# A change to a kernel

A Trainium2 kernel in Tile for eight cores. Each change is traced through the code before it is run; then its result is given, and at the end why.

## The reference

~~~python
import jax, jax.numpy as jnp
from jax import lax
import numpy as np
D_MODEL = 1024
BATCH = 1
SEQ = 2048
DEPTH = 1
CHUNK = 64
Q_BLOCK = 2 * CHUNK
CONV_WIDTH = 31
D_CONV = D_MODEL // 2
SB_HEADS = 8
SB_HEAD_DIM = 64
D_SB = SB_HEADS * SB_HEAD_DIM
EPS = 1e-6
IN_SIZES = (2 * D_CONV, D_CONV, D_SB, D_SB, D_SB, D_SB, D_MODEL, D_MODEL)
D_IN = sum(IN_SIZES)
IN_SPLITS = tuple(int(i) for i in np.cumsum(IN_SIZES)[:-1])
kernel_name = "hybrid_conformer_conv_stickbreaking_gated"
def rms_norm(x, g):
    xf = x.astype(jnp.float32)
    y = xf * lax.rsqrt(jnp.mean(xf * xf, axis=-1, keepdims=True) + EPS)
    return (y * g.astype(jnp.float32)).astype(x.dtype)
def layer_norm(x, g, b):
    xf = x.astype(jnp.float32)
    mu = jnp.mean(xf, axis=-1, keepdims=True)
    xc = xf - mu
    var = jnp.mean(xc * xc, axis=-1, keepdims=True)
    y = xc * lax.rsqrt(var + EPS) * g.astype(jnp.float32) + b.astype(jnp.float32)
    return y.astype(x.dtype)
def conformer_conv_branch(glu_in, gate, w_dw, b_dw, ln_g, ln_b, w_proj):
    a, b = jnp.split(glu_in, 2, axis=-1)
    u = a * jax.nn.sigmoid(b)
    u = lax.conv_general_dilated(
        u, w_dw[:, None, :].astype(u.dtype), window_strides=(1,),
        padding=[(CONV_WIDTH - 1, 0)],
        dimension_numbers=("NWC", "WIO", "NWC"),
        feature_group_count=D_CONV) + b_dw
    u = layer_norm(u, ln_g, ln_b)
    u = jax.nn.silu(u) * jax.nn.silu(gate)
    return u @ w_proj
def stick_breaking_attention(q, k, v):
    scale = SB_HEAD_DIM ** -0.5
    seq = q.shape[1]
    outs = []
    for start in range(0, seq, Q_BLOCK):
        end = start + Q_BLOCK
        qb = q[:, start:end]
        kb = k[:, :end]
        vb = v[:, :end]
        z = jnp.einsum("bqhd,bkhd->bhqk", qb, kb,
                       preferred_element_type=jnp.float32) * scale
        t_idx = start + jnp.arange(Q_BLOCK)[:, None]
        s_idx = jnp.arange(end)[None, :]
        mask = s_idx < t_idx
        log_beta = jax.nn.log_sigmoid(z)
        log_1m_beta = jnp.where(mask, log_beta - z, 0.0)
        suffix = lax.cumsum(log_1m_beta, axis=3, reverse=True) - log_1m_beta
        weights = jnp.where(mask, jnp.exp(log_beta + suffix), 0.0)
        outs.append(jnp.einsum("bhqk,bkhd->bqhd", weights.astype(v.dtype), vb))
    return jnp.concatenate(outs, axis=1)
def head_rms_norm(x, g):
    xf = x.astype(jnp.float32)
    y = xf * lax.rsqrt(jnp.mean(xf * xf, axis=-1, keepdims=True) + EPS)
    return (y * g.astype(jnp.float32)).astype(x.dtype)
def setup_float32(seed: int = 0) -> dict:
    key = jax.random.key(0)
    ks = jax.random.split(key, 16)
    f32 = jnp.float32
    x = jax.random.normal(ks[0], (BATCH, SEQ, D_MODEL), f32)
    c = jax.random.normal(ks[1], (BATCH, D_MODEL), f32)
    w_ada = jax.random.normal(ks[2], (DEPTH, D_MODEL, 3 * D_MODEL), f32) * (0.1 * D_MODEL ** -0.5)
    b_small = 0.02 * jax.random.normal(ks[3], (DEPTH, 3 * D_MODEL), f32)
    b_ada = b_small + jnp.concatenate(
        [jnp.zeros((DEPTH, 2 * D_MODEL), f32), jnp.ones((DEPTH, D_MODEL), f32)], axis=-1)
    norm_g = 1.0 + 0.02 * jax.random.normal(ks[4], (DEPTH, D_MODEL), f32)
    w_in = jax.random.normal(ks[5], (DEPTH, D_MODEL, D_IN), f32) * D_MODEL ** -0.5
    q_gain = 1.0 + 0.02 * jax.random.normal(ks[6], (DEPTH, SB_HEAD_DIM), f32)
    k_gain = 1.0 + 0.02 * jax.random.normal(ks[7], (DEPTH, SB_HEAD_DIM), f32)
    w_dw = jax.random.normal(ks[8], (DEPTH, CONV_WIDTH, D_CONV), f32) * CONV_WIDTH ** -0.5
    b_dw = 0.02 * jax.random.normal(ks[9], (DEPTH, D_CONV), f32)
    ln_g = 1.0 + 0.02 * jax.random.normal(ks[10], (DEPTH, D_CONV), f32)
    ln_b = 0.02 * jax.random.normal(ks[11], (DEPTH, D_CONV), f32)
    w_conv_out = jax.random.normal(ks[12], (DEPTH, D_CONV, D_MODEL), f32) * D_CONV ** -0.5
    w_sb_out = jax.random.normal(ks[13], (DEPTH, D_SB, D_MODEL), f32) * D_SB ** -0.5
    w_out = jax.random.normal(ks[14], (DEPTH, D_MODEL, D_MODEL), f32) * D_MODEL ** -0.5
    return {"x": x, "c": c, "w_ada": w_ada, "b_ada": b_ada, "norm_g": norm_g, "w_in": w_in,
            "q_gain": q_gain, "k_gain": k_gain, "w_dw": w_dw, "b_dw": b_dw, "ln_g": ln_g,
            "ln_b": ln_b, "w_conv_out": w_conv_out, "w_sb_out": w_sb_out, "w_out": w_out}
def reference_float32(x, c, w_ada, b_ada, norm_g, w_in, q_gain, k_gain, w_dw, b_dw, ln_g, ln_b,
              w_conv_out, w_sb_out, w_out):
    bsz, seq, _ = x.shape
    c_act = jax.nn.silu(c)
    for l in range(DEPTH):
        mod = c_act @ w_ada[l] + b_ada[l]
        shift, scale, gate = jnp.split(mod[:, None, :], 3, axis=-1)
        h = rms_norm(x, norm_g[l]) * (1.0 + scale) + shift
        u = h @ w_in[l]
        glu_in, gate_a, q, k, v, gate_b, m_a, m_b = jnp.split(u, IN_SPLITS, axis=-1)
        y_a = conformer_conv_branch(glu_in, gate_a, w_dw[l], b_dw[l], ln_g[l], ln_b[l], w_conv_out[l])
        q = head_rms_norm(q.reshape(bsz, seq, SB_HEADS, SB_HEAD_DIM), q_gain[l])
        k = head_rms_norm(k.reshape(bsz, seq, SB_HEADS, SB_HEAD_DIM), k_gain[l])
        v = v.reshape(bsz, seq, SB_HEADS, SB_HEAD_DIM)
        o = stick_breaking_attention(q, k, v).reshape(bsz, seq, D_SB)
        y_b = (o * jax.nn.silu(gate_b)) @ w_sb_out[l]
        y = jax.nn.sigmoid(m_a) * y_a + jax.nn.sigmoid(m_b) * y_b
        x = x + gate * (y @ w_out[l])
    return x
_drawn_inputs = setup_float32
def setup_float32(seed=0):
    import zlib
    import numpy as np
    out = dict(_drawn_inputs(seed))
    spreads = {}
    factors = {'norm_g': 6.537, 'q_gain': 8.0, 'k_gain': 8.0, 'b_dw': 7.866, 'ln_g': 8.0, 'ln_b': 8.0}
    for name, (base, spread) in spreads.items():
        noise = np.random.default_rng([zlib.crc32(name.encode()), seed]).standard_normal(out[name].shape)
        drawn = base * np.exp(spread * noise) if base else spread * noise
        out[name] = __import__('jax').numpy.asarray(drawn.astype(out[name].dtype))
    for name, factor in factors.items():
        out[name] = (out[name] * factor).astype(out[name].dtype)
    return out
def setup_inputs():
    return {k: jnp.asarray(v).astype(jnp.bfloat16) for k, v in setup_float32(0).items()}
def reference(**inputs):
    out = reference_float32(**{k: v.astype(jnp.float32) for k, v in inputs.items()})
    return jax.tree.map(lambda v: v.astype(jnp.bfloat16), out)
~~~

## The kernel

This version passes the check below.

~~~python
import numpy as np
import ml_dtypes
from contextlib import ExitStack
import concourse.bass as bass
import concourse.tile as tile
from concourse import mybir
from concourse.replica_groups import get_cc_xor_peer_info
BF = mybir.dt.bfloat16
F32 = mybir.dt.float32
ACTF = mybir.ActivationFunctionType
ALU = mybir.AluOpType
AX = mybir.AxisListType
EPS = 1e-6
NC = 8
GROUPS = [list(range(NC))]
def input_shard_spec():
    cores = ("core_a", "core_b", "hbm")
    return {
        "w_ada": (None, None, cores),
        "b_ada": (None, cores),
    }
def _consts():
    eye = np.eye(128, dtype=np.float32)
    rev = eye[::-1].copy()
    a = np.arange(128)
    mask = np.where(a[None, :] > a[:, None], 0.0, -30000.0).astype(np.float32)
    ones = np.full((128, 128), 1.0 / 512, np.float32)
    return np.concatenate([eye, rev, mask, ones], axis=1).astype(ml_dtypes.bfloat16)
def kernel(tc, ins, outs):
    nc = tc.nc
    with ExitStack() as es:
        es.enter_context(tc.manual_schedule())
        _body(tc, nc, es, ins, outs[0])
def _body(tc, nc, es, ins, out):
    PE, ACT, DVE, POOL, SP = nc.tensor, nc.scalar, nc.vector, nc.gpsimd, nc.sync
    x32 = ins["x"][0].rearrange("(n h) d -> n h d", h=32)
    x128 = ins["x"][0].rearrange("(n h) d -> n h d", h=128)
    w_in = ins["w_in"][0].rearrange("(k p) n -> p k n", p=128)
    consts = nc.inline_tensor(_consts(), name="kconsts")
    eyef = nc.inline_tensor(np.eye(24, dtype=np.float32), name="keyef")
    flags = np.ones((NC, 128, 1), np.float32)
    flags[0] = 0.0
    flagt = nc.inline_tensor(flags, name="kflags")
    pw = es.enter_context(tc.sbuf_pool(name="pw", bufs=1))
    mm = es.enter_context(tc.psum_pool(name="mm", bufs=2))
    pa = es.enter_context(tc.sbuf_pool(name="pa", bufs=1))
    early = tc.sbuf_pool(name="early", bufs=1)
    pe_ = early.__enter__()
    p1 = tc.psum_pool(name="p1", bufs=1)
    pp = p1.__enter__()
    def load(dst, src, n=512):
        for c in range(0, src.shape[-1], n):
            SP.dma_start(out=dst[:, c : c + n], in_=src[:, c : c + n])
    cc = pe_.tile([128, 8], BF, name="cc")
    ACT.dma_start(out=cc[:], in_=ins["c"][0].rearrange("(p k) -> p k", k=8))
    wada = pe_.tile([128, 8, 384], BF, name="wada")
    wa = ins["w_ada"][0].rearrange("(p k) n -> p k n", k=8)
    for h in range(2):
        ACT.dma_start(out=wada[:, 4 * h : 4 * h + 4, :], in_=wa[:, 4 * h : 4 * h + 4, :])
    bada = pe_.tile([1, 384], BF, name="bada")
    POOL.dma_start(out=bada[:], in_=ins["b_ada"][:, :])
    kc = pw.tile([128, 512], BF, name="kc")
    POOL.dma_start(out=kc[:], in_=consts[:, :])
    eye = kc[:, 0:128]
    rev = kc[:, 128:256]
    maskb = kc[:, 256:384]
    on512 = kc[:, 384:512]
    ng = pe_.tile([8, 128], BF, name="ng")
    POOL.dma_start(out=ng[:], in_=ins["norm_g"][0].rearrange("(a b) -> a b", b=128))
    ef = pw.tile([24, 24], F32, name="ef")
    POOL.dma_start(out=ef[:], in_=eyef[:, :])
    wdwr = pe_.tile([31, 512], BF, name="wdwr")
    POOL.dma_start(out=wdwr[:], in_=ins["w_dw"][0])
    rows = pe_.tile([14, 128], BF, name="rows")
    POOL.dma_start(out=rows[12:13, 0:64], in_=ins["q_gain"][:, :])
    POOL.dma_start(out=rows[13:14, 0:64], in_=ins["k_gain"][:, :])
    pid = SP.partition_id()
    xt = pw.tile([128, 2, 1024], BF, name="xt")
    SP.dma_start(out=xt[:, 0, :], in_=x128[bass.ds(pid, 1), :, :].rearrange("a p d -> (a p) d"))
    SP.dma_start(out=xt[:, 1, :], in_=x128[bass.ds(pid + 8, 1), :, :].rearrange("a p d -> (a p) d"))
    wqkv = pw.tile([128, 8, 1536], BF, name="wqkv", tag="slotm")
    for k in range(2):
        load(wqkv[:, k, 0:1024], w_in[:, k, 1536:2560])
    epst = pw.tile([128, 1], F32, name="epst")
    DVE.memset(epst[:], EPS)
    zero = pw.tile([128, 1], F32, name="zero")
    DVE.memset(zero[:], 0.0)
    idle = pw.tile([128, 128], BF, name="idle")
    DVE.memset(idle[:], 0.0)
    def keep_warm(n):
        ps = mm.tile([128, 512], F32, name="warm_ps", tag="mm")
        for i in range(n):
            PE.matmul(ps[:], lhsT=idle[:], rhs=idle[:].unsqueeze(1).broadcast_to([128, 4, 128]), start=i == 0, stop=i == n - 1)
    keep_warm(6)
    ss = pe_.tile([128, 3], F32, name="ss")
    DVE.memset(ss[:], 1024.0)
    csg = pe_.tile([128, 8], F32, name="csg")
    ACT.activation(csg[:], cc[:], ACTF.Sigmoid)
    warm = pe_.tile([128, 1], F32, name="warm")
    ACT.activation(warm[:], epst[:], ACTF.Sqrt)
    cact = pe_.tile([128, 8], BF, name="cact")
    DVE.tensor_mul(cact[:], csg[:], cc[:])
    mod_ps = mm.tile([1, 384], F32, name="mod_ps", tag="mm")
    for k in range(8):
        PE.matmul(mod_ps[:], lhsT=cact[:, k : k + 1], rhs=wada[:, k, :], start=k == 0, stop=k == 7)
    modr = pe_.tile([1, 384], F32, name="modr")
    DVE.tensor_add(modr[:], mod_ps[:], bada[:])
    keep_warm(11)
    mod24 = pw.tile([24, 128], F32, name="mod24")
    with tc.collective(replica_groups=GROUPS, shared_outs=[mod24[:]], sems=1) as col:
        (sem,) = col.sems
        inc = col.remote_dma_broadcast_einops(
            mod24[:],
            modr[:].rearrange("o (j e) -> o j e", e=128),
            remote_sem=sem,
            repeat="R o j e -> S (R j o) e",
        )
        col.wait_inc(sem, inc, acquire=[mod24[:]])
    DVE.tensor_copy(wqkv[0:1, 2:8, 0:1].rearrange("p k o -> p (k o)"), modr[0:1, 0:6])
    for k in range(2, 8):
        load(wqkv[:, k, 0:1024], w_in[:, k, 1536:2560])
    xh = pe_.tile([64, 1024], BF, name="xh")
    SP.dma_start(
        out=xh[0:32, :], in_=x32[bass.ds((pid * 4 + 63) % 64, 1), :, :].rearrange("a p d -> (a p) d")
    )
    SP.dma_start(out=xh[32:64, :], in_=x32[bass.ds(pid * 4 + 31, 1), :, :].rearrange("a p d -> (a p) d"))
    flag = pw.tile([128, 1], F32, name="flag")
    SP.dma_start(out=flag[:], in_=flagt[bass.ds(pid, 1), :, :].rearrange("a p d -> (a p) d"))
    for k in range(8):
        load(wqkv[:, k, 1024:1536], w_in[:, k, 2560:3072])
    wglu = pw.tile([128, 8, 1024], BF, name="wglu", tag="slotg")
    for k in range(8):
        load(wglu[:, k, :], w_in[:, k, 0:1024])
    wgab = pw.tile([128, 8, 1024], BF, name="wgab", tag="sloth")
    wga = wgab[:, :, 0:512]
    wgb = wgab[:, :, 512:1024]
    for k in range(8):
        load(wga[:, k, :], w_in[:, k, 1024:1536])
    for k in range(8):
        load(wgb[:, k, :], w_in[:, k, 3072:3584])
    rcv = pw.tile([128, 8, 4, 128], BF, name="rcv")
    sq = pe_.tile([128, 1024], BF, name="sq")
    rs0 = pe_.tile([128, 3], F32, name="rs0")
    rs = pe_.tile([128, 3], F32, name="rs")
    dhi = pe_.tile([128, 3, 128], BF, name="dhi")
    dlo = pe_.tile([128, 3, 128], BF, name="dlo")
    def scale_diag(a):
        ACT.activation(rs0[:, a : a + 1], ss[:, a : a + 1], ACTF.Sqrt, scale=1.0 / 1024, bias=epst[:])
        DVE.reciprocal(rs[:, a : a + 1], rs0[:, a : a + 1])
        DVE.tensor_scalar(dhi[:, a, :], eye, rs[:, a : a + 1], None, op0=ALU.mult)
        DVE.scalar_tensor_tensor(dlo[:, a, :], eye, rs[:, a : a + 1], dhi[:, a, :], op0=ALU.mult, op1=ALU.subtract)
    sq2 = pe_.tile([128, 1024], BF, name="sq2")
    ACT.activation(sq[:], xt[:, 0, :], ACTF.Square, accum_out=ss[:, 0:1])
    DVE.scalar_tensor_tensor(
        sq2[:], xt[:, 1, :], 1.0, xt[:, 1, :], op0=ALU.mult, op1=ALU.mult, accum_out=ss[:, 1:2]
    )
    scale_diag(0)
    scale_diag(1)
    POOL.dma_start(out=rows[12:13, 64:128], in_=ins["q_gain"][:, :])
    POOL.dma_start(out=rows[13:14, 64:128], in_=ins["k_gain"][:, :])
    POOL.dma_start(out=rows[0:4, :], in_=ins["b_dw"][0].rearrange("(a b) -> a b", b=128))
    POOL.dma_start(out=rows[4:8, :], in_=ins["ln_g"][0].rearrange("(a b) -> a b", b=128))
    POOL.dma_start(out=rows[8:12, :], in_=ins["ln_b"][0].rearrange("(a b) -> a b", b=128))
    POOL.memset(rcv[64:128], 0.0)
    gps = mm.tile([128, 8], BF, name="gps", tag="mm")
    PE.transpose(gps[:], ng[:], eye[0:8, 0:8])
    ngc = pw.tile([128, 8], F32, name="ngc")
    DVE.tensor_copy(ngc[:], gps[:])
    hT = pw.tile([128, 8, 320], BF, name="hT")
    xps = [pp.tile([128, 2, 256], F32, name="xp", tag="x", bufs=4) for _ in range(4)]
    for q in range(4):
        for i in range(2):
            j = 2 * q + i
            for a in range(2):
                o_ = xps[q][:, i, 128 * a : 128 * a + 128]
                lw = xt[:, a, 128 * j : 128 * j + 128]
                PE.matmul(o_, lhsT=lw, rhs=dhi[:, a, :], start=True, stop=False)
                PE.matmul(o_, lhsT=lw, rhs=dlo[:, a, :], start=False, stop=True)
    mps = mm.tile([128, 24], F32, name="mps", tag="mm")
    PE.transpose(mps[:], mod24[:], ef[:])
    keep_warm(4)
    gs = pw.tile([128, 8], F32, name="gs")
    shf = pw.tile([128, 8], F32, name="shf")
    DVE.scalar_tensor_tensor(gs[:], mps[:, 8:16], 1.0, ngc[:], op0=ALU.add, op1=ALU.mult)
    DVE.tensor_copy(shf[:], mps[:, 0:8])
    def modulate(eng, o_, i_, j):
        if eng is DVE:
            DVE.tensor_scalar(o_, i_, gs[:, j : j + 1], shf[:, j : j + 1], op0=ALU.mult, op1=ALU.add)
        else:
            ACT.activation(o_, i_, ACTF.Identity, bias=shf[:, j : j + 1], scale=gs[:, j : j + 1])
    for j in range(8):
        modulate(
            (DVE, ACT)[j % 2],
            hT[:, j, :].rearrange("p (a c) -> p a c", a=2)[:, :, 32:160],
            xps[j // 2][:, j % 2, :].rearrange("p (a c) -> p a c", a=2),
            j,
        )
    ACT.activation(sq[0:64, :], xh[:], ACTF.Square, accum_out=ss[0:64, 2:3])
    scale_diag(2)
    def hrev(j):
        return hT[:, j, :].rearrange("p (a c) -> p a c", a=2)[:, :, 159:31:-1]
    def hone(j, a):
        return hT[:, j, 160 * a + 32 : 160 * a + 160]
    def hfwd(j):
        return hT[:, j, :].rearrange("p (a c) -> p a c", a=2)[:, :, 32:160]
    mhl = pw.tile([128, 2, 128], BF, name="mhl")
    DVE.memset(mhl[:], 0.0)
    DVE.tensor_copy(mhl[0:24, 0, :], mod24[:])
    DVE.tensor_sub(mhl[0:24, 1, :], mod24[:], mhl[0:24, 0, :])
    cols = pw.tile([128, 14], F32, name="cols")
    gain = pw.tile([128, 1], F32, name="gain")
    wdwT = pw.tile([128, 4, 31], F32, name="wdwT")
    wdwB = pw.tile([128, 4, 31], BF, name="wdwB")
    diags = {}
    def small_columns():
        rps = mm.tile([128, 14], BF, name="rps", tag="mm")
        PE.transpose(rps[:], rows[:], eye[0:14, 0:14])
        dps = mm.tile([128, 4, 32], BF, name="dps", tag="mm")
        for t in range(4):
            PE.transpose(dps[:, t, 0:31], wdwr[:, 128 * t : 128 * t + 128], eye[0:31, 0:31])
        DVE.tensor_copy(cols[:], rps[:])
        DVE.tensor_scalar(gain[:], cols[:, 12:13], cols[:, 13:14], 0.125, op0=ALU.mult, op1=ALU.mult)
        DVE.tensor_copy(wdwT[:], dps[:, :, 0:31])
        DVE.tensor_copy(wdwB[:], dps[:, :, 0:31])
    def build_diag(t, a=0, b=31):
        if a == 0:
            diags[t] = pa.tile([128, 31, 128], BF, name="diag", tag="diag", bufs=2)
        POOL.tensor_mul(
            diags[t][:, a:b, :],
            eye.unsqueeze(1).broadcast_to([128, b - a, 128]),
            wdwB[:, t, a:b].unsqueeze(2).broadcast_to([128, b - a, 128]),
        )
    snd = pe_.tile([64, 8, 4, 128], BF, name="snd")
    sndv = pe_.tile([64, 8, 2, 128], BF, name="sndv")
    rcvv = pw.tile([64, 8, 2, 128], BF, name="rcvv")
    def qk_mm(a, i):
        qk = pp.tile([128, 512], F32, name="qk", tag="x", bufs=4)
        for k in range(8):
            PE.matmul(qk[:], lhsT=hone(k, a), rhs=wqkv[:, k, 512 * i : 512 * i + 512], start=k == 0, stop=k == 7)
        sqk = pe_.tile([128, 512], F32, name="sqk", tag="sqk", bufs=2)
        ACT.activation(sqk[:], qk[:], ACTF.Square)
        s8 = pe_.tile([128, 8], F32, name="s8", tag="s8", bufs=2)
        DVE.tensor_reduce(s8[:], sqk[:].rearrange("p (h d) -> p h d", d=64), axis=AX.X, op=ALU.add)
        r8 = pe_.tile([128, 8], F32, name="r8", tag="r8", bufs=2)
        ACT.activation(r8[:], s8[:], ACTF.Sqrt, scale=1.0 / 64, bias=epst[:])
        i8 = pe_.tile([128, 8], F32, name="i8", tag="i8", bufs=2)
        DVE.reciprocal(i8[:], r8[:])
        qn = pe_.tile([128, 8, 64], BF, name="qn", tag="qn", bufs=3)
        DVE.tensor_mul(
            qn[:], qk[:].rearrange("p (h d) -> p h d", d=64), i8[:].unsqueeze(2).broadcast_to([128, 8, 64])
        )
        return qn
    def qk_tr(a, i, qn):
        tq = pp.tile([128, 4, 128], BF, name="tq", tag="t", bufs=2)
        for hp in range(4):
            PE.transpose(tq[:, hp, :], qn[:, 2 * hp : 2 * hp + 2, :].rearrange("p h d -> p (h d)"), rev)
        sv = snd[:, :, 2 * i + a, :].rearrange("p (m b) t -> p m b t", b=2)
        if i == 0:
            DVE.tensor_scalar(sv[:, :, 0, :], tq[0:64], gain[0:64, :], None, op0=ALU.mult)
            ACT.activation(sv[:, :, 1, :], tq[64:128], ACTF.Copy, scale=gain[64:128, :])
        else:
            DVE.tensor_copy(sv[:, :, 0, :], tq[0:64])
            ACT.copy(sv[:, :, 1, :], tq[64:128])
    vp = {}
    def v_half(hp, i):
        if i == 0:
            vp[hp] = mm.tile([128, 2, 256], F32, name="vps", tag="mm")
        vps = vp[hp]
        m = 2 * hp + i
        for k in range(8):
            PE.matmul(
                vps[:, i, :],
                lhsT=wqkv[:, k, 1024 + 128 * m : 1152 + 128 * m],
                rhs=hrev(k),
                start=k == 0,
                stop=k == 7,
            )
        if i == 1:
            sv = sndv[:, 4 * hp : 4 * hp + 4, :, :].rearrange("p (m a) c t -> p m a (c t)", a=2)
            DVE.tensor_copy(sv[:, :, 0, :], vps[0:64])
            ACT.copy(sv[:, :, 1, :], vps[64:128])
    def v_mm(hp):
        v_half(hp, 0)
        v_half(hp, 1)
    def halo_mm():
        hps = pp.tile([128, 8, 64], F32, name="hps", tag="x", bufs=4)
        for j in range(8):
            lw = xh[:, 128 * j : 128 * j + 128]
            PE.matmul(hps[:, j, :], lhsT=lw, rhs=dhi[0:64, 2, 0:64], start=True, stop=False)
            PE.matmul(hps[:, j, :], lhsT=lw, rhs=dlo[0:64, 2, 0:64], start=False, stop=True)
        return hps
    def halo_mod(hps):
        for j in range(8):
            halo_o = hT[:, j, :].rearrange("p (a c) -> p a c", a=2)[:, :, 0:32]
            modulate((DVE, ACT)[j % 2], halo_o, hps[:, j, :].rearrange("p (a c) -> p a c", a=2), j)
    q0 = qk_mm(0, 0)
    small_columns()
    q1 = qk_mm(0, 1)
    q2 = qk_mm(1, 0)
    qk_tr(0, 0, q0)
    q3 = qk_mm(1, 1)
    build_diag(0)
    build_diag(1)
    qk_tr(0, 1, q1)
    hps = halo_mm()
    v_mm(0)
    qk_tr(1, 0, q2)
    v_half(1, 0)
    qk_tr(1, 1, q3)
    halo_mod(hps)
    v_half(1, 1)
    f2 = "p r c t -> p r (c t)"
    with tc.collective(replica_groups=GROUPS, shared_outs=[rcv[0:64], rcvv[:]], sems=2) as col:
        for d_, s_, sem in ((rcv[0:64], snd[:], col.sems[0]), (rcvv[:], sndv[:], col.sems[1])):
            inc = col.remote_dma_broadcast_einops(
                d_.rearrange(f2), s_.rearrange(f2), remote_sem=sem, rearrange="R p S f -> S p R f"
            )
            col.wait_inc(sem, inc, acquire=[d_])
    wm = pw.tile([128, 8, 2048], BF, name="wm", tag="slotm")
    for c in range(4):
        for k in range(8):
            load(wm[:, k, 512 * c : 512 * c + 512], w_in[:, k, 3584 + 512 * c : 4096 + 512 * c])
    wco = pw.tile([128, 4, 1024], BF, name="wco")
    for k in range(4):
        load(wco[:, k, :], ins["w_conv_out"][0, 128 * k : 128 * k + 128, :])
    wsb = pw.tile([128, 4, 1024], BF, name="wsb")
    for k in range(4):
        load(wsb[:, k, :], ins["w_sb_out"][0, 128 * k : 128 * k + 128, :])
    p1.__exit__(None, None, None)
    early.__exit__(None, None, None)
    pl = es.enter_context(tc.sbuf_pool(name="pl", bufs=1))
    mm2 = es.enter_context(tc.psum_pool(name="mm2", bufs=1))
    zp = es.enter_context(tc.psum_pool(name="zp", bufs=2))
    tpp = es.enter_context(tc.psum_pool(name="tpp", bufs=2))
    op_ = es.enter_context(tc.psum_pool(name="op", bufs=1))
    turn = [0]
    def bank(shape, name):
        turn[0] = (turn[0] + 1) % 3
        if turn[0] == 2:
            return mm2.tile(shape, F32, name=name, tag="mm2")
        return mm.tile(shape, F32, name=name, tag="mm")
    u = pw.tile([128, 4, 320], BF, name="u")
    ga = pw.tile([128, 4, 256], BF, name="ga")
    gb = pw.tile([64, 8, 256], BF, name="gb")
    sm = pw.tile([128, 16, 256], BF, name="sm")
    yam = sm[:, 0:8, :]
    vsb = pa.tile([128, 16, 64], BF, name="vsb")
    def glu(t):
        b_ps = bank([128, 320], "b_ps")
        for k in range(8):
            PE.matmul(b_ps[:], lhsT=wglu[:, k, 512 + 128 * t : 640 + 128 * t], rhs=hT[:, k, :], start=k == 0, stop=k == 7)
            yield 320
        sg = pw.tile([128, 320], F32, name="sg", tag="sg", bufs=1)
        ACT.activation(sg[:], b_ps[:], ACTF.Sigmoid)
        a_ps = bank([128, 320], "a_ps")
        for k in range(8):
            PE.matmul(a_ps[:], lhsT=wglu[:, k, 128 * t : 128 * t + 128], rhs=hT[:, k, :], start=k == 0, stop=k == 7)
            yield 320
        DVE.tensor_mul(u[:, t, :], a_ps[:], sg[:])
        DVE.tensor_scalar(u[:, t, 0:32], u[:, t, 0:32], flag[:], None, op0=ALU.mult)
    def proj256(ps, w, c0):
        for k in range(8):
            PE.matmul(ps, lhsT=w[:, k, c0 : c0 + 128], rhs=hfwd(k), start=k == 0, stop=k == 7)
            yield 256
    def gate(w, hp, mid=()):
        g_ps = bank([128, 2, 256], "g_ps")
        for i in range(2):
            yield from proj256(g_ps[:, i, :], w, 256 * hp + 128 * i)
            if i == 0:
                for f, t in mid:
                    f(t)
        sg = pw.tile([128, 2, 256], F32, name="sgg", tag="sgg", bufs=1)
        ACT.activation(sg[:], g_ps[:], ACTF.Sigmoid)
        return g_ps, sg
    def gate_a(hp):
        g_ps, sg = yield from gate(wga, hp)
        DVE.tensor_mul(ga[:, 2 * hp : 2 * hp + 2, :], g_ps[:], sg[:])
    def gate_b(hp, mid=()):
        g_ps, sg = yield from gate(wgb, hp, mid)
        gv = gb[:, 4 * hp : 4 * hp + 4, :].rearrange("p (m a) t -> p m a t", a=2)
        DVE.tensor_mul(gv[:, :, 0, :], g_ps[0:64], sg[0:64])
        DVE.tensor_mul(gv[:, :, 1, :], g_ps[64:128], sg[64:128])
    def mgate(hp, mid=(), end=()):
        m_ps = bank([128, 2, 256], "m_ps")
        for i in range(2):
            yield from proj256(m_ps[:, i, :], wm, 256 * hp + 128 * i)
            if i == 0:
                for f, t in mid:
                    f(t)
        ACT.activation(sm[:, 2 * hp : 2 * hp + 2, :], m_ps[:], ACTF.Sigmoid)
        for f, t in end:
            f(t)
    uc = pl.tile([128, 4, 256], F32, name="uc")
    ucb = pl.tile([128, 4, 256], BF, name="ucb")
    def conv(t, n=31):
        c_ps = bank([128, 2, 128], "c_ps")
        uv = u[:, t, :].rearrange("p (a c) -> p a c", a=2)
        for j in range(n):
            PE.matmul(c_ps[:], lhsT=diags[t][:, j, :], rhs=uv[:, :, j + 2 : j + 130], start=j == 0, stop=j == n - 1)
            yield 256
        cv = c_ps[:].rearrange("p a c -> p (a c)")
        ACT.activation(uc[:, t, :], cv, ACTF.Identity, bias=cols[:, t : t + 1])
        if n == 31:
            ACT.activation(ucb[:, t, :], cv, ACTF.Identity, bias=cols[:, t : t + 1])
    def conv_dve(t, j0):
        uv = u[:, t, :].rearrange("p (a c) -> p a c", a=2)
        ucv = uc[:, t, :].rearrange("p (a c) -> p a c", a=2)
        for j in range(j0, 31):
            src = uv[:, :, j + 2 : j + 130]
            if j == 0:
                DVE.tensor_scalar(ucv, src, wdwT[:, t, 0:1], cols[:, t : t + 1], op0=ALU.mult, op1=ALU.add)
            else:
                DVE.scalar_tensor_tensor(ucv, src, wdwT[:, t, j : j + 1], ucv, op0=ALU.mult, op1=ALU.add)
            yield
    def conv_round(t):
        ACT.activation(ucb[:, t, :], uc[:, t, :], ACTF.Copy)
    u3 = pl.tile([128, 4, 256], BF, name="u3")
    xsq = pl.tile([128, 4, 256], BF, name="xsq")
    r1 = pl.tile([128, 256], F32, name="r1")
    lnp = {}
    def ln_mean():
        mean = bank([128, 256], "mean")
        for t in range(4):
            PE.matmul(mean[:], lhsT=on512, rhs=ucb[:, t, :], start=t == 0, stop=t == 3)
            yield 256
        for t in range(4):
            DVE.tensor_sub(uc[:, t, :], uc[:, t, :], mean[:])
    def ln_sq(t):
        ACT.activation(xsq[:, t, :], uc[:, t, :], ACTF.Square)
    def ln_var():
        var = bank([128, 256], "var")
        lnp[0] = var
        for t in range(4):
            PE.matmul(var[:], lhsT=on512, rhs=xsq[:, t, :], start=t == 0, stop=t == 3)
            yield 256
    def ln_std(_):
        ACT.activation(r1[:], lnp[0][:], ACTF.Sqrt, bias=epst[:])
    def ln_rec(_):
        DVE.reciprocal(r1[:], r1[:])
    sls = {}
    def ln_a(t):
        DVE.tensor_mul(uc[:, t, :], uc[:, t, :], r1[:])
    def ln_b(t):
        sl = pl.tile([128, 256], F32, name="sl", tag="sl", bufs=4)
        sls[t] = sl
        ACT.activation(sl[:], uc[:, t, :], ACTF.Sigmoid, scale=cols[:, 4 + t : 5 + t], bias=cols[:, 8 + t : 9 + t])
    def ln_c(t):
        sl = sls[t]
        DVE.tensor_scalar(
            uc[:, t, :], uc[:, t, :], cols[:, 4 + t : 5 + t], cols[:, 8 + t : 9 + t], op0=ALU.mult, op1=ALU.add
        )
        DVE.tensor_mul(sl[:], sl[:], ga[:, t, :])
        DVE.tensor_mul(u3[:, t, :], uc[:, t, :], sl[:])
    def ya(cp):
        y_ps = bank([128, 2, 256], "y_ps")
        for i in range(2):
            c0 = 256 * cp + 128 * i
            for k in range(4):
                PE.matmul(y_ps[:, i, :], lhsT=wco[:, k, c0 : c0 + 128], rhs=u3[:, k, :], start=k == 0, stop=k == 3)
                yield 256
        DVE.tensor_mul(yam[:, 2 * cp : 2 * cp + 2, :], y_ps[:], sm[:, 2 * cp : 2 * cp + 2, :])
    wo_ = {}
    def load_wo():
        wo = pw.tile([128, 8, 1024], BF, name="wo", tag="slotg")
        wo_[0] = wo
        for k in range(8):
            load(wo[:, k, :], ins["w_out"][0, 128 * k : 128 * k + 128, :])
    gbc = pl.tile([128, 1024], F32, name="gbc")
    def gate_bc():
        for q in range(2):
            g_ps = bank([128, 512], "gb_ps")
            for i in range(4):
                j = 16 + 4 * q + i
                for h in range(2):
                    PE.matmul(
                        g_ps[:, 128 * i : 128 * i + 128],
                        lhsT=eye[:, j : j + 1].broadcast_to([128, 128]),
                        rhs=mhl[:, h, :],
                        start=h == 0,
                        stop=h == 1,
                    )
                yield 256
            ACT.copy(gbc[:, 512 * q : 512 * q + 512], g_ps[:])
    def gate_wout(k0, k1):
        for k in range(k0, k1):
            POOL.tensor_mul(wo_[0][:, k, :], wo_[0][:, k, :], gbc[:])
    def kcol(t):
        return rcv[:, t % 8, 2 + t // 8, :]
    def vtrans():
        v_ps = tpp.tile([128, 16, 64], BF, name="v_ps", tag="tp")
        for t in range(16):
            PE.transpose(v_ps[:, t, :], rcvv[:, t % 8, t // 8, :], eye[0:64, 0:64])
        ACT.copy(vsb[:], v_ps[:])
    ostile = pl.tile([64, 2, 8, 128], BF, name="ostile")
    sw = {}
    def keys(t0, n):
        r = t0 % 8
        v = rcv[:, :, 2 + t0 // 8, :]
        return v[:, r : (r - n if r >= n else None) : -1, :]
    def score_chunk(T, c):
        nb = T + 1
        if c == 0:
            s = pa.tile([128, 2049], F32, name="s", tag="s", bufs=2)
            w = pl.tile([128, 2048], BF, name="w", tag="w", bufs=3)
            sw[T] = (s, w)
            POOL.memset(s[:, 0:1], 1.0)
        s, w = sw[T]
        qv = rcv[:, T % 8, T // 8, :]
        n = min(4, nb - c)
        z = zp.tile([128, 4, 128], F32, name="z", tag="z")
        b = 0
        if c == 0:
            PE.matmul(z[:, 0, :], lhsT=eye, rhs=maskb, start=True, stop=False)
            PE.matmul(z[:, 0, :], lhsT=qv, rhs=kcol(T), start=False, stop=True)
            b = 1
        while b < n:
            t0 = T - (c + b)
            m = min(n - b, t0 % 8 + 1)
            PE.matmul(z[:, b : b + m, :], lhsT=qv, rhs=keys(t0, m), start=True, stop=True)
            b += m
        ACT.activation(
            s[:, 1 + 128 * c : 1 + 128 * (c + n)],
            z[:, 0:n, :].rearrange("p b k -> p (b k)"),
            ACTF.Sigmoid,
            scale=-1.0,
        )
    def stick(T, a, b):
        s, w = sw[T]
        init = 1.0 if a == 0 else s[:, a : a + 1]
        DVE.tensor_tensor_scan(
            s[:, 1 + a : 1 + b],
            s[:, 1 + a : 1 + b],
            zero[:].broadcast_to([128, b - a]),
            init,
            op0=ALU.mult,
            op1=ALU.max,
        )
        POOL.tensor_sub(w[:, a:b], s[:, a:b], s[:, 1 + a : 1 + b])
    def first_half(T):
        nb = T + 1
        for c in range(0, nb, 4):
            score_chunk(T, c)
            if c == 4 and nb > 8:
                stick(T, 0, 1024)
            if c + 4 >= nb:
                stick(T, 1024 if nb > 8 else 0, 128 * nb)
            yield
    def second_half(T):
        nb = T + 1
        s, w = sw[T]
        o_ps = op_.tile([128, 64], F32, name="o_ps", tag="o")
        chunks = list(range(0, nb, 8))
        wts = []
        for c in chunks:
            n = min(8, nb - c)
            tp = tpp.tile([128, 1024], BF, name="wt_ps", tag="tp")
            for i in range(n):
                PE.transpose(tp[:, 128 * i : 128 * i + 128], w[:, 128 * (c + i) : 128 * (c + i) + 128], eye)
            wt = pa.tile([128, 1024], BF, name="wt", tag="wt", bufs=2)
            ACT.copy(wt[:, 0 : 128 * n], tp[:, 0 : 128 * n])
            wts.append(wt)
            yield
        for c, wt in zip(chunks, wts):
            for i in range(min(8, nb - c)):
                b = c + i
                PE.matmul(
                    o_ps[:],
                    lhsT=wt[:, 128 * i : 128 * i + 128],
                    rhs=vsb[:, T - b, :],
                    start=b == 0,
                    stop=b == nb - 1,
                )
            if c != chunks[-1]:
                yield
        ob = pa.tile([128, 64], BF, name="ob", tag="ob", bufs=2)
        ACT.copy(ob[:], o_ps[:])
        yield
        ot = op_.tile([64, 128], BF, name="ot", tag="o")
        PE.transpose(ot[:], ob[:], rev)
        ACT.copy(ostile[:, T // 8, T % 8, :], ot[:])
        yield
    small = {}
    S4 = ((3, 0), (2, 513), (0, 898), (1, 1027))
    def first_small():
        s = pa.tile([128, 2049], F32, name="s", tag="s", bufs=2)
        w = pl.tile([128, 2048], BF, name="w", tag="w", bufs=3)
        small["w"] = w
        for T, o in S4:
            POOL.memset(s[:, o : o + 1], 1.0)
        for group in (((3, 0),), ((2, 513), (0, 898)), ((1, 1027),)):
            z = zp.tile([128, 4, 128], F32, name="z", tag="z")
            c = 0
            for T, o in group:
                qv = rcv[:, T, 0, :]
                PE.matmul(z[:, c, :], lhsT=eye, rhs=maskb, start=True, stop=False)
                PE.matmul(z[:, c, :], lhsT=qv, rhs=kcol(T), start=False, stop=True)
                if T:
                    PE.matmul(z[:, c + 1 : c + 1 + T, :], lhsT=qv, rhs=keys(T - 1, T), start=True, stop=True)
                ACT.activation(
                    s[:, o + 1 : o + 129 + 128 * T],
                    z[:, c : c + T + 1, :].rearrange("p b k -> p (b k)"),
                    ACTF.Sigmoid,
                    scale=-1.0,
                )
                c += T + 1
            yield
        for T, o in S4:
            n = 128 * (T + 1)
            DVE.tensor_tensor_scan(
                s[:, o + 1 : o + 1 + n],
                s[:, o + 1 : o + 1 + n],
                zero[:].broadcast_to([128, n]),
                1.0,
                op0=ALU.mult,
                op1=ALU.max,
            )
        POOL.tensor_sub(w[:, 0:1283], s[:, 0:1283], s[:, 1:1284])
        yield
    def second_small():
        w = small["w"]
        blocks = [(T, o, b) for T, o in S4 for b in range(T + 1)]
        wts = []
        for c in (0, 5):
            tp = tpp.tile([128, 1024], BF, name="wt_ps", tag="tp")
            for i, (T, o, b) in enumerate(blocks[c : c + 5]):
                PE.transpose(tp[:, 128 * i : 128 * i + 128], w[:, o + 128 * b : o + 128 * b + 128], eye)
            wt = pa.tile([128, 1024], BF, name="wt", tag="wt", bufs=2)
            ACT.copy(wt[:, 0:640], tp[:, 0:640])
            wts.append(wt)
            yield
        o_ps = op_.tile([128, 4, 64], F32, name="o_ps", tag="o")
        for i, (T, o, b) in enumerate(blocks):
            PE.matmul(
                o_ps[:, T, :],
                lhsT=wts[i // 5][:, 128 * (i % 5) : 128 * (i % 5) + 128],
                rhs=vsb[:, T - b, :],
                start=b == 0,
                stop=b == T,
            )
        ob = pa.tile([128, 4, 64], BF, name="ob4")
        ACT.copy(ob[:], o_ps[:])
        yield
        ot = op_.tile([64, 4, 128], BF, name="ot", tag="o")
        for T in range(4):
            PE.transpose(ot[:, T, :], ob[:, T, :], rev)
        ACT.copy(ostile[:, 0, 0:4, :], ot[:])
        yield
    late = {}
    def open_late():
        t = pw.tile([128, 16384], BF, name="late", tag="slotm")
        t2 = pw.tile([128, 8192], BF, name="late2", tag="sloth")
        late["fall"] = [
            t2[:],
            t[:, 0:8192],
        ]
        late["fin"] = [t[:, 8192:9216], t[:, 9216:10240]]
        late["orecv"] = [t[0:64, 10240 + 1024 * i : 11264 + 1024 * i].rearrange("p (r d) -> p r d", r=8) for i in range(2)]
        late["yT"] = [t[:, 12288 + 1024 * i : 13312 + 1024 * i].rearrange("p (r d) -> p r d", r=8) for i in range(2)]
        late["og"] = [t[:, 14336 + 512 * i : 14848 + 512 * i].rearrange("p (r d) -> p r d", r=4) for i in range(2)]
        cm = tc.collective(
            replica_groups=GROUPS,
            shared_outs=[late["fall"][0], late["fall"][1], late["orecv"][0], late["orecv"][1]],
            sems=8,
        )
        late["cm"] = cm
        late["col"] = cm.__enter__()
    def send_o(a):
        col = late["col"]
        sem = col.sems[6 + a]
        inc = col.remote_dma_broadcast_einops(
            late["orecv"][a], ostile[:, a], remote_sem=sem, rearrange="R p S f -> S p R f"
        )
        col.wait_inc(sem, inc, acquire=[late["orecv"][a]])
    def gate_o(a):
        ts_ = slice(128 * a, 128 * a + 128)
        og = late["og"][a]
        orv = late["orecv"][a].rearrange("p (m b) t -> p m b t", b=2)
        gv = gb[:].rearrange("p (m b) t -> p m b t", b=2)
        for b in range(2):
            DVE.tensor_mul(og[64 * b : 64 * b + 64], orv[:, :, b, :], gv[:, :, b, ts_])
    def final_y(a, q):
        ts_ = slice(128 * a, 128 * a + 128)
        og = late["og"][a]
        yT = late["yT"][a]
        y_ps = bank([128, 4, 128], "yb_ps")
        for i in range(4):
            c0 = 512 * q + 128 * i
            for k in range(4):
                PE.matmul(y_ps[:, i, :], lhsT=wsb[:, k, c0 : c0 + 128], rhs=og[:, k, :], start=k == 0, stop=k == 3)
                yield 128
        tmp = pl.tile([128, 4, 128], F32, name="ytmp", tag="ytmp", bufs=2)
        DVE.tensor_mul(tmp[:], y_ps[:], sm[:, 8 + 4 * q : 12 + 4 * q, ts_])
        DVE.tensor_add(yT[:, 4 * q : 4 * q + 4, :], tmp[:], yam[:, 4 * q : 4 * q + 4, ts_])
    def final_out(a, n, group):
        yT = late["yT"][a]
        fin = late["fin"][a]
        wo = wo_[0]
        m = 1024 // n
        f_ps = [bank([128, m], "f_ps") for _ in group]
        for ks in ((0, 1, 2, 3), (4, 5, 6, 7)):
            for i, q in enumerate(group):
                qs = slice(m * q, m * q + m)
                for k in ks:
                    PE.matmul(f_ps[i][:], lhsT=yT[:, k, :], rhs=wo[:, k, qs], start=k == 0, stop=k == 7)
                    yield m
                if 7 in ks:
                    DVE.tensor_add(fin[:, qs], f_ps[i][:], xt[:, a, qs])
                    gather(a, q, n)
    def piece(a, q, n):
        m = 1024 // n
        return late["fall"][a][:, 8 * m * q : 8 * m * q + 8 * m].rearrange("p (r d) -> p r d", r=8)
    def gather(a, q, n):
        col = late["col"]
        sem = col.sems[q if a == 0 else 4 + q]
        m = 1024 // n
        dst = piece(a, q, n)
        for arm in tc.SwitchCoreId([mybir.EngineType.Pool], n=128):
            rank = arm.logical % NC
            if rank:
                peer = get_cc_xor_peer_info(arm.logical, rank, node_id_4=arm.node_id_4)
                col.remote_dma(
                    dst[:, rank, :],
                    late["fin"][a][:, m * q : m * q + m],
                    remote_sem=sem,
                    pid=peer.peer_pid,
                    routing_id=peer.peer_routing_id,
                    dma_engine_mask=peer.peer_dma_mask,
                )
            else:
                total = 0
                for r in range(1, NC):
                    peer = get_cc_xor_peer_info(arm.logical + r, r, node_id_4=arm.node_id_4)
                    total += bin(peer.peer_dma_mask).count("1")
                if (a, q) == (1, 0):
                    col.wait_entry_barrier(synchronizes=[late["fall"][0], late["fall"][1]])
                col.wait_inc(sem, total, acquire=[dst])
    def output(a, n):
        m = 1024 // n
        with tc.If(pid == 0):
            for q in range(n):
                o_ = out[0, 1024 * a : 1024 * a + 1024, m * q : m * q + m].rearrange("(r p) d -> p r d", p=128)
                SP.dma_start(out=o_[:, 0, :], in_=late["fin"][a][:, m * q : m * q + m])
                SP.dma_start(out=o_[:, 1:8, :], in_=piece(a, q, n)[:, 1:8, :])
    def call(f, *args):
        f(*args)
        yield 0
    def taps():
        yield from conv_dve(3, 0)
    def stream():
        yield from glu(3)
        yield from mgate(0)
        yield from glu(2)
        yield from mgate(1)
        yield from glu(0)
        yield from glu(1)
        yield from call(load_wo)
        yield from gate_bc()
        yield from conv(0)
        for c in range(4):
            build_diag(2, 8 * c, min(31, 8 * c + 8))
            if c == 0:
                g = gate_a(0)
            if c == 1:
                yield from g
                g = conv(1)
            for _ in range(8):
                n = next(g, None)
                if n is not None:
                    yield n
        yield from g
        yield from gate_a(1)
        yield from gate_b(0)
        yield from conv(2)
        for _ in tap:
            pass
        yield from mgate(2, end=[(conv_round, 3)])
        yield from mgate(3)
        yield from ln_mean()
        yield from mgate(4, mid=[(ln_sq, 0), (ln_sq, 1)], end=[(ln_sq, 2), (ln_sq, 3)])
        yield from mgate(5)
        yield from ln_var()
        yield from mgate(6, mid=[(ln_std, 0)], end=[(ln_rec, 0)])
        yield from mgate(7, mid=[(ln_a, 0), (ln_a, 1)], end=[(ln_a, 2), (ln_a, 3), (ln_b, 0), (ln_b, 1)])
        yield from gate_b(1, mid=[(ln_c, 0), (ln_b, 2), (ln_b, 3)])
        for t in range(1, 4):
            ln_c(t)
        while not half_done:
            yield 10**6
        yield from call(open_late)
        yield from call(send_o, 1)
        yield from ya(0)
        yield from ya(1)
        yield from call(gate_o, 1)
        yield from final_y(1, 0)
        yield from ya(2)
        yield from ya(3)
        yield from final_y(1, 1)
        yield from final_out(1, 2, (0,))
    half_done = []
    tap = taps()
    work = stream()
    def fill(n):
        while n > 0:
            c = next(work, None)
            if c is None:
                return
            n -= c
    def more_taps(n):
        for _ in range(n):
            next(tap, None)
    fill(5500)
    steps = []
    for T in range(15, 5, -1):
        steps += [(0, T)] + ([(1, T + 2)] if T <= 13 else [])
    steps += [(2, 0), (1, 7), (0, 5), (1, 6), (0, 4), (3, 0), (1, 5), (1, 4)]
    x = 1080
    for kind, T in steps:
        if kind == 0:
            for i, _ in enumerate(first_half(T)):
                fill(x)
                if T < 13 and i % 2 == 1:
                    more_taps(4)
            if T == 15:
                vtrans()
        elif kind == 1:
            if 6 <= T <= 13:
                gate_wout(13 - T, 14 - T)
            for _ in second_half(T):
                fill(x)
            if T == 8:
                half_done.append(1)
            more_taps(1)
        else:
            for _ in (first_small if kind == 2 else second_small)():
                fill(x)
    send_o(0)
    fill(10**9)
    last = [final_out(1, 2, (1,)), final_y(0, 0), final_y(0, 1), final_out(0, 4, (0, 1)), final_out(0, 4, (2, 3))]
    for i, g in enumerate(last):
        for _ in g:
            pass
        if i == 0:
            gate_o(0)
    late["cm"].__exit__(None, None, None)
    output(1, 2)
    output(0, 4)
~~~

## The check

Each version is built for the chip and then run in the instruction-level simulator with its race detector on. The run must end, and the outputs must be finite and agree with the reference within bounds. A version can fail by a data race, a semaphore race, a deadlock, NaN or inf, wrong values, a read of memory that it has not written, or a refusal by the build. The simulator fills memory that was never written with NaN and refuses most reads of bytes that still belong to an earlier tile. Tile gives a tile its slot at its first write; tiles of one tag take their slots in the order in which the code first writes them, while other ready work may be reordered; a deadlock over slots is found when the kernel is built. The race detector takes semaphore waits and drains, with what follows from them, as order. Queue order serves between TensorE's matmuls and transposes, except in the row-tile case below; on another engine it does not order a compute instruction's write after an earlier compute instruction's read, whatever the distance. It also counts as data races, when nothing orders them, two engines on one PSUM bank and 32-partition quadrant, reads included; two matmuls from different row tiles of one tiling mode into one bank and quadrant; and two Pool instructions in which different Q7 cores both read or both write the same 16 partitions, the cores being counted from each operand's start partition. A wait on an engine's compute instruction covers its earlier compute instructions. Most reads of SBUF or PSUM bytes last written under another tensor's name are refused, padding included.

## Change 1, to the kernel above

~~~diff
--- before.py
+++ after.py
@@ -372,9 +372,11 @@
         sg = pw.tile([128, 2, 256], F32, name="sgg", tag="sgg", bufs=1)
         ACT.activation(sg[:], g_ps[:], ACTF.Sigmoid)
         return g_ps, sg
-    def gate_a(hp):
+    def gate_a(hp, end=()):
         g_ps, sg = yield from gate(wga, hp)
         DVE.tensor_mul(ga[:, 2 * hp : 2 * hp + 2, :], g_ps[:], sg[:])
+        for f, t in end:
+            f(t)
     def gate_b(hp, mid=()):
         g_ps, sg = yield from gate(wgb, hp, mid)
         gv = gb[:, 4 * hp : 4 * hp + 4, :].rearrange("p (m a) t -> p m a t", a=2)
@@ -754,43 +756,41 @@
         yield from glu(0)
         yield from glu(1)
         yield from call(load_wo)
-        yield from gate_bc()
         yield from conv(0)
+        g = conv(1)
         for c in range(4):
             build_diag(2, 8 * c, min(31, 8 * c + 8))
-            if c == 0:
-                g = gate_a(0)
-            if c == 1:
-                yield from g
-                g = conv(1)
             for _ in range(8):
                 n = next(g, None)
                 if n is not None:
                     yield n
         yield from g
-        yield from gate_a(1)
-        yield from gate_b(0)
+        yield from gate_bc()
+        yield from gate_a(0)
         yield from conv(2)
         for _ in tap:
             pass
-        yield from mgate(2, end=[(conv_round, 3)])
-        yield from mgate(3)
+        yield from gate_a(1, end=[(conv_round, 3)])
+        yield from mgate(2)
         yield from ln_mean()
-        yield from mgate(4, mid=[(ln_sq, 0), (ln_sq, 1)], end=[(ln_sq, 2), (ln_sq, 3)])
-        yield from mgate(5)
+        yield from mgate(3, mid=[(ln_sq, 0), (ln_sq, 1)], end=[(ln_sq, 2), (ln_sq, 3)])
+        yield from mgate(4)
         yield from ln_var()
-        yield from mgate(6, mid=[(ln_std, 0)], end=[(ln_rec, 0)])
-        yield from mgate(7, mid=[(ln_a, 0), (ln_a, 1)], end=[(ln_a, 2), (ln_a, 3), (ln_b, 0), (ln_b, 1)])
-        yield from gate_b(1, mid=[(ln_c, 0), (ln_b, 2), (ln_b, 3)])
-        for t in range(1, 4):
-            ln_c(t)
+        yield from mgate(5, mid=[(ln_std, 0)], end=[(ln_rec, 0)])
+        yield from gate_b(0, mid=[(ln_a, 0), (ln_a, 1)])
+        for f, t in ((ln_a, 2), (ln_a, 3), (ln_b, 0), (ln_b, 1)):
+            f(t)
+        yield from mgate(6, mid=[(ln_c, 0), (ln_b, 2), (ln_b, 3)], end=[(ln_c, 1)])
+        yield from gate_b(1, mid=[(ln_c, 2)])
+        ln_c(3)
+        yield from mgate(7)
         while not half_done:
             yield 10**6
         yield from call(open_late)
         yield from call(send_o, 1)
         yield from ya(0)
+        yield from call(gate_o, 1)
         yield from ya(1)
-        yield from call(gate_o, 1)
         yield from final_y(1, 0)
         yield from ya(2)
         yield from ya(3)
@@ -818,13 +818,13 @@
         if kind == 0:
             for i, _ in enumerate(first_half(T)):
                 fill(x)
-                if T < 13 and i % 2 == 1:
+                if T < 14 and i % 2 == 1:
                     more_taps(4)
             if T == 15:
                 vtrans()
         elif kind == 1:
-            if 6 <= T <= 13:
-                gate_wout(13 - T, 14 - T)
+            if 4 <= T <= 11:
+                gate_wout(11 - T, 12 - T)
             for _ in second_half(T):
                 fill(x)
             if T == 8:
@@ -835,6 +835,7 @@
                 fill(x)
     send_o(0)
     fill(10**9)
+    keep_warm(4)
     last = [final_out(1, 2, (1,)), final_y(0, 0), final_y(0, 1), final_out(0, 4, (0, 1)), final_out(0, 4, (2, 3))]
     for i, g in enumerate(last):
         for _ in g:
~~~

### Trace

1. The diff, hunk by hunk.
- `gate_a(hp, end=())`: callbacks after the `ga` multiply.
- `stream()`: `gate_bc` moves from before `conv(0)` to after `conv(1)`; `gate_a(0)` follows it; `gate_a(1)` (with `conv_round(3)`), `gate_b(0)`, `mgate(2..7)` and the layer-norm callbacks are reordered; `gate_o(1)` moves before `ya(1)`. Touches the `mm`/`mm2` banks, `gbc`, `ga`, `gb`, `sm`, `uc`, `ucb`, `r1`, `sl`.
- Driver: `more_taps(4)` from `T < 14`.
- `gate_wout(11 - T, 12 - T)` for `4 <= T <= 11`, before 13 to 6; touches `wo`, `gbc`.
- `keep_warm(4)` after `fill(10**9)`; touches tag `mm`.

2. `gate_a` with `end`: `conv_round(3)` reads `uc[:, 3, :]`. The line `for _ in tap: pass` stands before `gate_a(1, ...)`, so all 31 taps are issued first, and Tile puts the DVE-to-ACT wait in. `ln_mean` reads `ucb` after `mgate(2)`, with t = 0..2 written by the three `conv` calls. Closed.

3. `conv(1)` beside `build_diag(2, ...)`: tag `diag` has 2 slots, and `diags[2]` replaces `diags[0]`. Its last reader is `conv(0)`, issued in full before the loop. The loop makes 32 `next` calls; 31 yield, and the 32nd runs the closing activations. The pieces 0:8, 8:16, 16:24 and 24:31 cover 31 taps before `conv(2)`.

4. Layer norm. `ln_var` fills `var`; `ln_std` reads it in the middle of `mgate(5)`, one bank request later, while three banks rotate, so no slot cycle arises. `ln_rec` follows, then `ln_a` 0, 1 in `gate_b(0)`, `ln_a` 2, 3 and `ln_b` 0, 1 after it, `ln_c(0)`, `ln_b` 2, 3, then `ln_c` 1, 2, 3. Each `ln_c(t)` comes after its `ln_b(t)`, and `ga` is complete since `gate_a(1)`. `sl` has 4 slots for 4 tiles. `u3` is complete before `ya(0)`.

5. Late slots. `open_late` reuses `slotm` and `sloth`. The last `wm` reader is `mgate(7)` and the last `wgab` reader is `gate_b(1)`, both issued earlier. `gate_o(1)` needs `gb` and the received `orecv`; `send_o(1)` with its `wait_inc` precedes it. All of `sm` is written before `ya` and `final_y`.

6. `more_taps` from T = 13 reads `u[:, 3, :]`. `glu(3)` yields 16 × 320 = 5120, under the 5500 of the first `fill`, so `u[:, 3]` is written there. Closed.

7. `keep_warm(4)`: `mm` and `idle` are still open. Earlier tenants have been read by DVE or ACT; the next matmuls on that bank follow in TensorE order with `start`. Closed.

8. Is `gbc` written before the first `gate_wout`? First-half steps 15 to 12 take 4 fills each, 11 to 9 take 3 each, and second halves 15 to 12 take 5 each: 16 + 9 + 20 = 45 fills before step (1, 11). At no less than 1080 each, plus 5500, that is 54100 of work. `gate_bc` ends at 28672 + 7936 + 7936 + 2048 = 46592. So both `gbc` and `wo` exist. Closed.

9. Is every `wo` block scaled before `final_out(1, 2, (0,))` reads it inside the stream? The program order of the calls decides which value the read gets. Fills before `half_done`: first halves 32, second halves 15 to 8 are 8 × 5 = 40, total 72. Afterwards: (2,0) uses 73–76, (1,7) 77–79, (0,5) 80–81, (1,6) 82–84, (0,4) 85–86, (3,0) 87–90, (1,5) 91–93, then (1,4).
The new `gate_wout` scales k = 0..3 at T = 11..8, k = 4 before fill 77, k = 5 before fill 82, k = 6 before fill 91, k = 7 before fill 94.

10. The stream, counted in yields. The first fill takes `glu(3)` and 2 yields of `mgate(0)`. Fills 1–3 take the other 14 and one 320; fills 4–7 take the last 15 of `glu(2)` plus one of `mgate(1)`; fills 8–10 take its last 15; fills 11–18 take 32 yields of `glu(0)` and `glu(1)`. From `conv(0)` to `mgate(7)` there are 269 yields of 256, five to a fill: fills 19–71 take 265, and fill 72 takes 4, leaving 56, then meets `yield 10**6`. `half_done` is set next.

11. Fill 73 takes 5 of `ya(0)`; 74 takes 3 and 2 of `ya(1)`; 75 takes 5; 76 takes 1 and 7 of `final_y(1, 0)` at 128; 77 takes 9. Fills 78–80 take 15 of the 16 in `ya(2)` and `ya(3)`; 81 takes 1 and 7 of `final_y(1, 1)`; 82 takes 9. `final_out` yields 512, three to a fill: fill 83 issues k = 0, 1, 2; fill 84 issues 3, 4, 5; fill 85 issues 6, 7.

12. Fill 85 lies in step (0, 4). The reads of `wo[:, 6, 0:512]` and `wo[:, 7, 0:512]` therefore come before their multiplication by `gbc`, at fills 91 and 94. In the old order k = 7 was scaled at (1, 6), before fill 82, ahead of the read. Tile orders the later Pool write after the PE read, so this is no race: the bytes are loaded and finite, only unscaled.

13. Size: rows 1024–2047, columns 0–511 get 2 of 8 contraction blocks without the gate. The gate is 1 plus noise of about 0.06 (0.1 × rms of silu, plus 0.02). The error there is near 3% of the branch on average, a few times that in outlying columns. The bounds are not printed, so a loose one could admit it.

14. Weighing: the reordering, slots and banks close. The unscaled `wo` blocks 6 and 7 are certain on every schedule, since the order is fixed by the Python calls. The forecast is wrong values, tempered by the gate being close to one.

Verdict before the run: it gives wrong values (chance of passing: 40 in 100).

### Result

The version gave wrong values.

~~~text
AssertionError: relative error 2.034732e-02 > 2e-2
assert 0.02034731895903786 < 0.02
~~~

## Trying a fix

Step 12 found it: 0.02034731895903786 against 0.02 fits `final_out(1, 2, (0,))` reading `wo` blocks 6 and 7 unscaled. All eight blocks must be scaled before fill 83 and after `gate_bc`. Two blocks per step at T = 11..8 keep the late start and finish before fill 73.

~~~diff
--- before.py
+++ after.py
@@ -824,6 +824,6 @@
                 vtrans()
         elif kind == 1:
-            if 4 <= T <= 11:
-                gate_wout(11 - T, 12 - T)
+            if 8 <= T <= 11:
+                gate_wout(22 - 2 * T, 24 - 2 * T)
             for _ in second_half(T):
                 fill(x)
~~~

The pairs are 0:2, 2:4, 4:6 and 6:8, so each block is multiplied once, and all before `half_done` lets the stream reach `final_out`. Step (1, 11) comes after 45 fills, by which `gbc` and `wo` are written. No tile or slot is added; Pool only gets two multiplies per step. The remaining risk is that the excess over 0.02, being small, has another source, but the other reorderings keep every value. Chance of passing: 91 in 100.

The patched version passed the check.

The pass confirms that the excess over the bound came from the unscaled blocks. The patch cures the fault: the reads of blocks 6 and 7 now come after their multiplies in program order, so Tile makes them wait for the Pool writes. The bound that the try gave for all eight blocks, before fill 83, is stricter than needed: each block must be scaled before its own read, which for blocks 6 and 7 is in fill 85. The patch was not run on a chip. It gives up the spread of one block per step over eight steps, but keeps the later start. Calling `gate_wout` for blocks 6 and 7 in `stream()` just before `final_out(1, 2, (0,))`, and dropping their later scaling, would also put the scaling before the reads (not run).

## Why change 1 failed

The deciding rule is Tile's: the order of the Python calls fixes which value a read receives, and Tile's dependencies keep that order. Before the change only the placement of the calls protected these reads: no line ties `final_out` to the last `gate_wout`. A chip would compute the same wrong values, since the instructions themselves are ordered that way (not run).

The trace in hindsight. The forecast was right, by the true cause. Steps 9 to 12 decided it, and their fill counts hold when recounted.

Step 13's open doubt, whether an unprinted bound would admit the error, is settled: it was exceeded narrowly. Its size estimate, about 3% of the branch in a quarter of the output, was rough; the one overall figure in the message neither confirms nor contradicts it.

The trace named no second fault, and the patched version, which keeps the other hunks, showed none.

To carry over. When a change moves an in-place scaling of weights to later calls in a hand-interleaved schedule, count the trips at which every block is scaled and at which the earliest consumer is issued; an ordered read of the unscaled block raises no race.
